# A change to a kernel

A Trainium2 kernel in Tile for eight cores. Each change is traced through the code before it is run; then its result is given, and at the end why.

## The inputs

From the reference program:

~~~python
D_MODEL = 2048
BATCH = 1
SEQ = 256
DEPTH = 1
GRID_W = 64
N_DIFF_HEADS = 8
DIFF_QK_DIM = 64
DIFF_V_DIM = 2 * DIFF_QK_DIM
DIFF_QK_COLS = N_DIFF_HEADS * 2 * DIFF_QK_DIM
DIFF_WIDTH = N_DIFF_HEADS * DIFF_V_DIM
Q_BLOCK = 128
N_NA_HEADS = 8
NA_HEAD_DIM = 128
NA_WIDTH = N_NA_HEADS * NA_HEAD_DIM
NA_KR_MAX = 8
NA_KC = 16
NA_SPAN = 2 * NA_KC
IN_COLS = 2 * DIFF_QK_COLS + DIFF_WIDTH + 3 * NA_WIDTH + 2 * D_MODEL
D_FF = 5632
CONV_W = 3
LN_EPS = 1e-5
RMS_EPS = 1e-5
DEEPNORM_ALPHA = (2.0 * DEPTH) ** 0.25
DEEPNORM_BETA = (8.0 * DEPTH) ** -0.25
kernel_name = "hybrid_diffattn_natten_convffn_deepnorm"
_drawn_inputs = setup_float32
def setup_float32(seed: int = 0) -> dict:
    key = jax.random.key(0)
    ks = jax.random.split(key, 21)
    f32 = jnp.float32
    n = lambda k, shape, s: jax.random.normal(k, shape, f32) * s
    L = DEPTH
    return {
        "x": jax.random.normal(ks[0], (BATCH, SEQ, D_MODEL), f32),
        "w_in": n(ks[1], (L, D_MODEL, IN_COLS), D_MODEL ** -0.5),
        "b_in": n(ks[2], (L, IN_COLS), 0.02),
        "lam_q1": n(ks[3], (L, DIFF_QK_DIM), 0.1),
        "lam_k1": n(ks[4], (L, DIFF_QK_DIM), 0.1),
        "lam_q2": n(ks[5], (L, DIFF_QK_DIM), 0.1),
        "lam_k2": n(ks[6], (L, DIFF_QK_DIM), 0.1),
        "subln_g": 1.0 + n(ks[7], (L, DIFF_V_DIM), 0.02),
        "rpb": n(ks[8], (L, N_NA_HEADS, 2 * NA_KR_MAX - 1, 2 * NA_KC - 1), 0.02),
        "w_branch_a": n(ks[9], (L, DIFF_WIDTH, D_MODEL), DIFF_WIDTH ** -0.5),
        "w_branch_b": n(ks[10], (L, NA_WIDTH, D_MODEL), NA_WIDTH ** -0.5),
        "w_out": n(ks[11], (L, D_MODEL, D_MODEL), DEEPNORM_BETA * D_MODEL ** -0.5),
        "ln1_g": 1.0 + n(ks[12], (L, D_MODEL), 0.02),
        "ln1_b": n(ks[13], (L, D_MODEL), 0.02),
        "w_up": n(ks[14], (L, D_MODEL, 2 * D_FF), D_MODEL ** -0.5),
        "conv_w": n(ks[15], (L, CONV_W, 2 * D_FF), CONV_W ** -0.5),
        "conv_b": n(ks[16], (L, 2 * D_FF), 0.02),
        "w_down": n(ks[17], (L, D_FF, D_MODEL), DEEPNORM_BETA * D_FF ** -0.5),
        "ln2_g": 1.0 + n(ks[18], (L, D_MODEL), 0.02),
        "ln2_b": n(ks[19], (L, D_MODEL), 0.02),
    }
def setup_float32(seed=0):
    import zlib
    import numpy as np
    out = dict(_drawn_inputs(seed))
    spreads = {}
    factors = {'lam_q1': 8.0,
     'lam_k1': 6.632,
     'lam_q2': 34.297,
     'lam_k2': 3.084,
     'subln_g': 8.0,
     'rpb': 64.0,
     'ln1_g': 2.77,
     'conv_b': 6.401,
     'ln2_g': 8.067,
     'ln2_b': 8.287,
     'ln1_b': 6.197}
    for name, (base, spread) in spreads.items():
        noise = np.random.default_rng([zlib.crc32(name.encode()), seed]).standard_normal(out[name].shape)
        drawn = base * np.exp(spread * noise) if base else spread * noise
        out[name] = __import__('jax').numpy.asarray(drawn.astype(out[name].dtype))
    for name, factor in factors.items():
        out[name] = (out[name] * factor).astype(out[name].dtype)
    return out
def setup_inputs():
    return {k: jnp.asarray(v).astype(jnp.bfloat16) for k, v in setup_float32(0).items()}
~~~

## The kernel

This version passes the check below.

~~~python
import contextlib
import math
import ml_dtypes
import numpy as np
import concourse.bass as bass
import concourse.tile as tile
from concourse import mybir
F32 = mybir.dt.float32
BF16 = mybir.dt.bfloat16
ACT = mybir.ActivationFunctionType
ALU = mybir.AluOpType
AX = mybir.AxisListType
ALL = ("core_a", "core_b", "hbm")
ALPHA = 2.0 ** 0.25
LAMBDA_INIT = 0.8 - 0.6 * math.exp(0.0)
EPS = 1e-5
SEGS = ((0, 128), (128, 128))
DEPTH = 3
ENGINES = {
    mybir.EngineType.PE,
    mybir.EngineType.DVE,
    mybir.EngineType.Activation,
    mybir.EngineType.Pool,
    mybir.EngineType.SP,
}
GROUPS = [list(range(8))]
def input_shard_spec():
    return {
        "ln1_g": (None, ALL),
        "ln1_b": (None, ALL),
        "w_branch_a": (None, None, ALL),
        "w_branch_b": (None, None, ALL),
        "w_out": (None, None, ALL),
        "w_down": (None, None, ALL),
        "ln2_g": (None, ALL),
        "ln2_b": (None, ALL),
    }
P_SLOPE, P_QSCALE, P_LAM, P_RMS, P_GAIN, P_GAIN1 = 0, 2, 4, 5, 6, 7
def _consts():
    p = np.arange(128)
    ident = np.eye(128)
    q = np.arange(256).reshape(2, 128)
    k = np.arange(256)
    alib = -np.abs(q[:, :, None] - k[None, None, :]).transpose(1, 0, 2).reshape(128, 512)
    c = p % 64
    kc = k % 64
    start = np.clip(c - 8, 0, 48)
    valid = (kc[None, :] >= start[:, None]) & (kc[None, :] < start[:, None] + 16)
    mask = np.where(valid, 0.0, -1e30)
    flip = np.zeros((128, 128))
    for rr in range(2):
        for j in range(64):
            flip[rr * 64 + j, rr * 64 + 63 - j] = 1.0
    tables = np.stack(
        [np.concatenate([alib, 0 * flip], axis=1), np.concatenate([mask, mask, flip], axis=1)]
    )
    par = np.zeros((8, 128, 8))
    for r in range(8):
        kind, i = r % 2, r // 2
        if kind == 0:
            par[r, :, P_SLOPE] = 2.0 ** -(2 * i + 1)
            par[r, :, P_SLOPE + 1] = 2.0 ** -(2 * i + 2)
            par[r, 0:64, P_QSCALE] = 0.125
            par[r, 64:128, P_QSCALE + 1] = 0.125
            par[r, :, P_LAM] = 1.0
            par[r, :, P_RMS] = -0.5
            par[r, :, P_GAIN] = 1.0 - LAMBDA_INIT
        else:
            par[r, :, P_SLOPE : P_SLOPE + 2] = 1.0
            par[r, :, P_QSCALE] = 128.0 ** -0.5
            par[r, :, P_GAIN1] = 1.0
    return ident, tables, par
def kernel(tc: tile.TileContext, ins: dict, outs: list) -> None:
    with tc.manual_schedule(engines=ENGINES):
        _kernel(tc, ins, outs)
def _kernel(tc, ins, outs):
    nc = tc.nc
    out = outs[0]
    PE, V, S, P = nc.tensor, nc.vector, nc.scalar, nc.gpsimd
    def flat(name, offset, ap):
        t = ins[name]
        base = t[tuple(slice(None) for _ in t.shape)]
        return bass.AP(base.tensor, base.offset + offset, ap)
    ident_np, tables_np, par_np = _consts()
    ident_d = nc.inline_tensor(ident_np.astype(ml_dtypes.bfloat16), name="c_ident")
    tables_d = nc.inline_tensor(tables_np.astype(ml_dtypes.bfloat16), name="c_tables")
    par_d = nc.inline_tensor(par_np.astype(np.float32), name="c_par")
    with (
        tc.sbuf_pool(name="sb", bufs=1) as sb,
        tc.psum_pool(name="pp", bufs=8) as pp,
    ):
        early_cm = tc.sbuf_pool(name="early", bufs=1)
        early = early_cm.__enter__()
        def ps(shape, dtype=F32):
            return pp.tile(shape, dtype, tag="ps", name="ps")
        def mm(o, w, r, start, stop):
            PE.matmul(o, w, r, start=start, stop=stop, skip_group_check=True)
        xT = sb.tile([128, 16, 256], BF16, name="xT")
        oh_all = [sb.tile([128, 8, 256], BF16, name=f"oh_all{h}") for h in range(2)]
        y_all = [sb.tile([128, 8, 2, 128], BF16, name=f"y_all{s}") for s in range(2)]
        u_all = sb.tile([128, 2, 8, 2, 129], BF16, name="u_all")
        st_all = sb.tile([8, 2, 2, 256], BF16, name="st_all")
        g_all = sb.tile([128, 5, 8, 256], BF16, name="g_all")
        gt_all = sb.tile([128, 4, 256], BF16, name="gt_all")
        s2_all = [sb.tile([128, 8, 6], F32, name=f"s2_all{s}") for s in range(2)]
        o_all = [sb.tile([128, 8, 256], BF16, name=f"o_all{s}") for s in range(2)]
        ident = sb.tile([128, 128], BF16, name="ident")
        wq = early.tile([128, 16, 256], BF16, name="wq")
        wk_ = early.tile([128, 16, 256], BF16, name="wk_")
        wv = early.tile([128, 16, 256], BF16, name="wv")
        wg = early.tile([128, 2, 16, 256], BF16, name="wg")
        cst = early.tile([128, 640], BF16, name="cst")
        stg = early.tile([8, 128], BF16, name="stg")
        sts = early.tile([5, 128], BF16, name="sts")
        stc = early.tile([128, 128], BF16, name="stc")
        vec = sb.tile([128, 8], F32, name="vec")
        lvec = sb.tile([128, 5], F32, name="lvec")
        cvec = sb.tile([128, 44], F32, name="cvec")
        wa = sb.tile([128, 8, 256], BF16, name="wa")
        wb = sb.tile([128, 8, 256], BF16, name="wb")
        wo = sb.tile([128, 16, 256], BF16, name="wo")
        wu = sb.tile([128, 16, 1472], BF16, name="wu")
        par = sb.tile([128, 8], F32, name="par")
        bv = early.tile([1, 256], BF16, name="bv")
        lamv = early.tile([128, 4, 64], BF16, name="lamv")
        rel = early.tile([128, 2, 2, 256], BF16, name="rel")
        g2 = sb.tile([128, 256], BF16, name="g2")
        b2 = sb.tile([128, 256], BF16, name="b2")
        def mat(name):
            return ins[name][0]
        queue = []
        def load(dst, src, depth=None, after=None):
            i = nc.sync.dma_start(out=dst, in_=src)
            waits = [] if after is None else [after]
            if depth is not None and len(queue) >= depth:
                waits.append(queue[-depth])
            for w in waits:
                tc.add_manual_dep(
                    i.ins, w.ins.name,
                    mybir.DependencyInfo(mybir.DependencyClass.Sync, mybir.DependencyReason.DATA),
                    reason="loads give way to exchanges",
                )
            queue.append(i)
        ones = sb.tile([128, 128], BF16, name="ones")
        onesm = sb.tile([8, 128], BF16, name="onesm")
        epst = sb.tile([128, 1], F32, name="epst")
        onet = sb.tile([128, 1], F32, name="onet")
        xot = sb.tile([128, 2, 256], BF16, name="xot")
        def body(cc, stack):
            sems = list(cc.sems)
            def bcast(dst, src, pat, **how):
                s = sems.pop(0)
                n = cc.remote_dma_broadcast_einops(dst, src, remote_sem=s, repeat=pat, **how)
                cc.wait_inc(s, n, acquire=[dst])
            xf = wg[:, 0].rearrange("p k c -> p (k c)").rearrange("p (t c) -> p t c", t=2)
            x2 = ins["x"][0].rearrange("(t p) c -> p t c", p=128)
            def load_x(c, eng):
                eng.dma_start(out=xf[:, :, c * 512 : (c + 1) * 512], in_=x2[:, :, c * 512 : (c + 1) * 512])
            load_x(0, S)
            S.dma_start(out=ident[:], in_=ident_d[:, :])
            load_x(1, S)
            pid = nc.partition_id()
            kind, pair = pid & 1, pid >> 1
            col0 = kind * 3072 + pair * 256
            S.preload_act_table_set("natural_log_exp_and_others")
            P.memset(stc[:], 0.0)
            V.memset(ones[:], 1.0)
            V.memset(xot[:], 0.0)
            V.memset(onesm[:], 1.0 / 2048.0)
            V.memset(epst[:], EPS)
            V.memset(onet[:], 1.0)
            bi = ins["b_in"]
            w2 = mat("w_in").rearrange("(k p) c -> p k c", p=128)
            def load_qkv(dst, g, ks, after=None):
                for k in ks:
                    load(dst[:, k : k + 4, :], w2[:, k : k + 4, bass.ds(col0 + g * 1024, 256)], after=after)
            def load_gate(g):
                for k in range(0, 16, 4):
                    load(wg[:, g, k : k + 4, :], w2[:, k : k + 4, bass.ds(pid * 256 + 6144 + 2048 * g, 256)])
            load_qkv(wq, 0, (0,))
            load_x(2, nc.sync)
            load_qkv(wq, 0, (4,))
            load_x(3, nc.sync)
            load_qkv(wq, 0, (8, 12))
            for g in range(2):
                P.dma_start(
                    out=stg[2 * g : 2 * g + 2, :],
                    in_=bi[0, bass.ds(col0 + g * 1024, 256)].rearrange("(m c) -> m c", c=128),
                )
            for g in range(2):
                P.dma_start(
                    out=stg[4 + 2 * g : 6 + 2 * g, :],
                    in_=bi[0, bass.ds(pid * 256 + 6144 + 2048 * g, 256)].rearrange("(m c) -> m c", c=128),
                )
            P.dma_start(out=par[:], in_=par_d[bass.ds(pid, 1), :, :].rearrange("o p f -> p (o f)"))
            warm = ps([128, 2, 256])
            for _ in range(6):
                mm(warm[:], ones[:], xot[:], True, True)
            def turn_x(c):
                for half in range(2):
                    px = ps([128, 2, 256], BF16)
                    k0 = 4 * c + 2 * half
                    for k in range(2):
                        for t in range(2):
                            PE.transpose(
                                px[:, k, t * 128 : (t + 1) * 128], xf[:, t, (k0 + k) * 128 : (k0 + k + 1) * 128], ident[:]
                            )
                    (V.tensor_copy, S.copy)[half](xT[:, k0 : k0 + 2, :], px[:])
            P.dma_start(out=sts[0:1, :], in_=ins["subln_g"][0:1, :])
            for j, n in enumerate(("ln1_g", "ln1_b")):
                P.dma_start(out=sts[1 + 2 * j : 3 + 2 * j, :], in_=ins[n][0, :].rearrange("(m c) -> m c", c=128))
            P.dma_start(out=bv[:], in_=bi[0:1, bass.ds(col0 + 2048, 256)])
            for i, n in enumerate(("lam_q1", "lam_k1", "lam_q2", "lam_k2")):
                P.dma_start(out=lamv[:, i, :], in_=flat(n, 0, [[0, 128], [1, 64]]))
            for t in range(4):
                src = ins["conv_w"][0, t, :] if t < 3 else ins["conv_b"][0, :]
                src = src.rearrange("(g c) -> g c", c=5632)
                for g in range(2):
                    P.dma_start(
                        out=stc[11 * t + 5 * g : 11 * t + 5 * g + 5, :],
                        in_=src[g, bass.ds(pid * 704, 640)].rearrange("(i c) -> i c", c=128),
                    )
                    P.dma_start(
                        out=stc[11 * t + 10 : 11 * t + 11, 64 * g : 64 * g + 64],
                        in_=src[g : g + 1, bass.ds(pid * 704 + 640, 64)],
                    )
            P.dma_start(out=g2[:], in_=flat("ln2_g", 0, [[0, 128], [1, 256]]))
            P.dma_start(out=b2[:], in_=flat("ln2_b", 0, [[0, 128], [1, 256]]))
            load_qkv(wk_, 1, range(0, 16, 4))
            load(cst[:], tables_d[bass.ds(kind, 1), :, :].rearrange("o p f -> p (o f)"))
            for h in range(2):
                for t in range(2):
                    for rr in range(2):
                        nc.sync.dma_start(
                            out=rel[rr * 64 : (rr + 1) * 64, h, t, :].rearrange("p (r c) -> p r c", r=4),
                            in_=flat(
                                "rpb", pair * 930 + (h * 465 + (7 - 2 * t - rr) * 31 - 48), [[1, 64], [31, 4], [1, 64]]
                            ),
                        )
                load_qkv(wv, 2, (0, 4) if h == 0 else (8, 12))
            def load_to(dst, n, ks, after=None):
                src = mat(n).rearrange("(k p) c -> p k c", p=128)
                for k in ks:
                    load(dst[:, k : k + 4], src[:, k : k + 4], DEPTH, after)
            wup = mat("w_up").rearrange("(k p) (g c) -> p k g c", p=128, c=5632)
            up_parts = {
                "g0": (0, 0, 256, 0, 4), "v0": (1, 0, 256, 768, 4),
                "g1": (0, 256, 448, 256, 2), "v1": (1, 256, 448, 1024, 2),
            }
            chunks = [(part, k) for part in up_parts for k in range(0, 16, up_parts[part][4])]
            def load_up(n, after, depth=DEPTH):
                for _ in range(min(n, len(chunks))):
                    part, k = chunks.pop(0)
                    g, c0, c1, d0, kk = up_parts[part]
                    load(
                        wu[:, k : k + kk, d0 : d0 + c1], wup[:, k : k + kk, g, bass.ds(pid * 704 + c0, c1)], depth, after
                    )
            tmp_cm = tc.sbuf_pool(name="tmp", bufs=1, reuse_waits="tile")
            tmp = tmp_cm.__enter__()
            def v1(r):
                return vec[:, r : r + 1]
            def qk_mm(pq, w, order):
                for k in order:
                    for h in range(2):
                        mm(pq[:, h, :], w[:, k, h * 128 : (h + 1) * 128], xT[:, k, :], k == 0 and h == 0, k == 15)
            pq = ps([128, 2, 256])
            turn_x(0)
            turn_x(1)
            for c in range(4):
                qk_mm(pq, wq, range(4 * c, 4 * c + 4))
                if c < 2:
                    turn_x(c + 2)
            load_gate(0)
            load_gate(1)
            nc.sync.dma_start(out=xot[:], in_=xT[:, bass.ds(pid * 2, 2), :])
            load_to(wa, "w_branch_a", (0, 4))
            load_to(wb, "w_branch_b", (0, 4))
            load_to(wo, "w_out", (0,))
            pk = [ps([128, 256]) for _ in range(2)]
            for k in range(16):
                mm(pk[0][:], wk_[:, k, 0:128], xT[:, k, :], k == 0, k == 15)
            pvec = ps([128, 8], BF16)
            PE.transpose(pvec[:], stg[:], ident[0:8, 0:8])
            V.tensor_copy(vec[:], pvec[:])
            qz = tmp.tile([128, 2, 2, 256], BF16, name="qz")
            bq1 = tmp.tile([128, 2], F32, name="bq1")
            V.tensor_scalar(bq1[:], vec[:, 0:2], par[:, P_QSCALE + 1 : P_QSCALE + 2], None, ALU.mult)
            for h in range(2):
                V.tensor_scalar(qz[:, h, 0, :], pq[:, h, :], v1(h), par[:, P_QSCALE : P_QSCALE + 1], ALU.add, ALU.mult)
            for h in range(2):
                S.activation(
                    qz[:, h, 1, :], pq[:, h, :], ACT.Identity, bias=bq1[:, h : h + 1],
                    scale=par[:, P_QSCALE + 1 : P_QSCALE + 2],
                )
            slid = tmp.tile([128, 2, 128], BF16, name="slid")
            for h in range(2):
                V.tensor_scalar(slid[:, h, :], ident[:], par[:, P_SLOPE + h : P_SLOPE + h + 1], None, ALU.mult)
            lprod = tmp.tile([128, 2, 64], F32, name="lprod")
            V.tensor_tensor(lprod[:], lamv[:, 0::2, :], lamv[:, 1::2, :], ALU.mult)
            ldot = tmp.tile([128, 2], F32, name="ldot")
            V.tensor_reduce(ldot[:], lprod[:], AX.X, ALU.add)
            lexp = tmp.tile([128, 2], F32, name="lexp")
            S.activation(lexp[:], ldot[:], ACT.Exp)
            nlam = tmp.tile([128, 1], F32, name="nlam")
            V.tensor_scalar(nlam[:], lexp[:, 1:2], lexp[:, 0:1], -LAMBDA_INIT, ALU.subtract, ALU.add)
            V.tensor_tensor(nlam[:], nlam[:], par[:, P_LAM : P_LAM + 1], ALU.mult)
            for k in range(16):
                mm(pk[1][:], wk_[:, k, 128:256], xT[:, k, :], k == 0, k == 15)
            kk_ = [tmp.tile([128, 256], BF16, name=f"kk{h}") for h in range(2)]
            S.activation(kk_[0][:], pk[0][:], ACT.Identity, bias=v1(2))
            V.tensor_scalar(kk_[1][:], pk[1][:], v1(3), None, ALU.add)
            am = [tmp.tile([128, 2, 256], BF16, name=f"am{h}") for h in range(2)]
            held = []
            def normalise(h, t, sm, pe):
                rc = tmp.tile([128, 2], F32, name="rc", bufs=2)
                V.reciprocal(rc[:], sm[:])
                V.tensor_scalar(pe[:, 1, :], pe[:, 1, :], rc[:, 1:2], nlam[:], ALU.mult, ALU.mult)
                V.scalar_tensor_tensor(am[h][:, t, :], pe[:, 0, :], rc[:, 0:1], pe[:, 1, :], ALU.mult, ALU.add)
            for h in range(2):
                for t in range(2):
                    sc = ps([128, 2, 256])
                    mm(
                        sc[:], slid[:, h, :],
                        cst[:, t * 256 : (t + 1) * 256].unsqueeze(1).broadcast_to((128, 2, 256)), True, False,
                    )
                    mm(sc[:, 0, :], cst[:, 512:640], rel[:, h, t, :], False, False)
                    for j in range(2):
                        mm(sc[:, j, :], qz[:, h, j, t * 128 : (t + 1) * 128], kk_[h][:], False, True)
                    nm = tmp.tile([128, 2], F32, name="nm", bufs=4)
                    V.tensor_reduce(nm[:], sc[:], AX.X, ALU.max, negate=True)
                    sm = tmp.tile([128, 2], F32, name="sm", bufs=4)
                    pe = tmp.tile([128, 2, 256], F32, tag="pe", name="pe", bufs=4)
                    for j in range(2):
                        S.activation(
                            pe[:, j, :], sc[:, j, :], ACT.Exp, bias=nm[:, j : j + 1], accum_out=sm[:, j : j + 1]
                        )
                    held.append((h, t, sm, pe))
            for args in held:
                normalise(*args)
            vt = [tmp.tile([128, 256], BF16, name=f"vt{t}") for t in range(2)]
            pv = {}
            def value_mm(t, k0, k1):
                if k0 == 0:
                    pv[t] = ps([128, 256])
                for k in range(k0, k1):
                    mm(pv[t][:], xT[:, k, t * 128 : (t + 1) * 128], wv[:, k, :], k == 0, False)
                if k1 == 16:
                    mm(pv[t][:], ones[0:1, :], bv[:], False, True)
                    S.copy(vt[t][:], pv[t][:])
            value_mm(0, 0, 16)
            value_mm(1, 0, 4)
            pg = {}
            sig = [sb.tile([128, 4, 128], F32, name=f"sig{s}") for s in range(2)]
            def gate_mm(g, s, k0, k1):
                if k0 == 0:
                    pg[g, s] = ps([128, 2, 128])
                for k in range(k0, k1):
                    for m in range(2):
                        mm(
                            pg[g, s][:, m, :], wg[:, g, k, m * 128 : (m + 1) * 128],
                            xT[:, k, s * 128 : (s + 1) * 128], k == 0 and m == 0, k == 15,
                        )
            def sigmoid(g, s):
                zt = tmp.tile([128, 2, 128], F32, name="zt", bufs=2)
                for m in range(2):
                    V.tensor_scalar(zt[:, m, :], pg[g, s][:, m, :], v1(4 + 2 * g + m), -80.0, ALU.add, ALU.max)
                d = sig[s][:, 2 * g : 2 * g + 2, :]
                S.activation(d, zt[:], ACT.Exp, scale=-1.0)
                S.activation(d, d, ACT.Ln, bias=onet[:])
                S.activation(d, d, ACT.Exp, scale=-1.0)
            po = [None, None]
            osq = tmp.tile([128, 2, 256], BF16, name="osq")
            orl = tmp.tile([128, 2, 256], F32, name="orl")
            oh = sb.tile([128, 2, 256], BF16, name="oh")
            def turn(h):
                pt = ps([128, 2, 256], BF16)
                for kt in range(2):
                    for t in range(2):
                        PE.transpose(
                            pt[:, kt, t * 128 : (t + 1) * 128], am[h][:, t, kt * 128 : (kt + 1) * 128], ident[:]
                        )
                aT = tmp.tile([128, 2, 256], BF16, name=f"aT{h}")
                V.tensor_copy(aT[:], pt[:])
                return aT
            def weigh(h, aT):
                po[h] = ps([128, 256])
                for kt in range(2):
                    mm(po[h][:], vt[kt][:, h * 128 : (h + 1) * 128], aT[:, kt, :], kt == 0, kt == 1)
                S.activation(osq[:, h, :], po[h][:], ACT.Square)
            def rms_mm(h):
                mm(pss[:, h, :], ones[:], osq[:, h, :], True, True)
            def rms():
                S.activation(orl[:], pss[:], ACT.Ln, bias=epst[:], scale=1.0 / 128.0)
                S.activation(orl[:], orl[:], ACT.Exp, scale=par[:, P_RMS : P_RMS + 1])
                for h in range(2):
                    i = V.scalar_tensor_tensor(oh[:, h, :], po[h][:], sgl[:], orl[:, h, :], ALU.mult, ALU.mult)
                    bcast(oh_all[h][:], oh[:, h, :], "R p f -> S p R f")
                return i
            aT0 = turn(0)
            value_mm(1, 4, 16)
            aT1 = turn(1)
            weigh(0, aT0)
            gate_mm(0, 0, 0, 2)
            weigh(1, aT1)
            pl = ps([128, 5], BF16)
            PE.transpose(pl[:], sts[:], ident[0:5, 0:5])
            V.tensor_copy(lvec[:], pl[:])
            sgl = sb.tile([128, 1], F32, name="sgl")
            V.tensor_scalar(sgl[:], lvec[:, 0:1], par[:, P_GAIN : P_GAIN + 1], par[:, P_GAIN1 : P_GAIN1 + 1], ALU.mult, ALU.add)
            pss = ps([128, 2, 256])
            rms_mm(0)
            gate_mm(0, 0, 2, 6)
            rms_mm(1)
            mark = rms()
            load_to(wo, "w_out", (4, 8, 12), mark)
            load_up(3, mark, 4)
            gate_mm(0, 0, 6, 16)
            gate_mm(1, 0, 0, 16)
            sigmoid(0, 0)
            gate_mm(0, 1, 0, 16)
            sigmoid(1, 0)
            sigmoid(0, 1)
            gate_mm(1, 1, 0, 4)
            pxm = ps([128, 256])
            for k in range(2):
                mm(pxm[:], ones[:], xT[:, k, :], k == 0, k == 1)
            xa = sb.tile([128, 2, 256], F32, name="xa")
            pab = [ps([128, 2, 2, 128]) for _ in range(2)]
            def branch_mm(s, h):
                for m in range(2):
                    for j in range(2):
                        w = (wa, wb)[j]
                        for i in range(4):
                            mm(
                                pab[s][:, m, j, :], w[:, 2 * i + h, m * 128 : (m + 1) * 128],
                                oh_all[h][:, 2 * i + j, s * 128 : (s + 1) * 128],
                                (h, j, m, i) == (0, 0, 0, 0), h == 1 and i == 3,
                            )
            def branch_out(s):
                ysend = sb.tile([128, 2, 128], BF16, name=f"ysend{s}")
                yt = tmp.tile([128, 2, 2, 128], F32, tag="pe", name="yt", bufs=4)
                sg = sig[s][:].rearrange("p (j m) f -> p m j f", m=2)
                for m in range(2):
                    V.tensor_tensor(yt[:, m], pab[s][:, m], sg[:, m], ALU.mult)
                    i = V.tensor_tensor(ysend[:, m], yt[:, m, 0], yt[:, m, 1], ALU.add)
                bcast(y_all[s][:], ysend[:], "R p m f -> S p R m f")
                return i
            branch_mm(0, 0)
            branch_mm(0, 1)
            load_up(2, branch_out(0), 4)
            gate_mm(1, 1, 4, 16)
            sigmoid(1, 1)
            branch_mm(1, 0)
            branch_mm(1, 1)
            load_up(1, branch_out(1))
            for m in range(2):
                V.scalar_tensor_tensor(xa[:, m, :], pxm[:], -1.0 / 256.0, xot[:, m, :], ALU.mult, ALU.add)
            pcv = ps([128, 128], BF16)
            PE.transpose(pcv[:], stc[:], ident[:])
            V.tensor_copy(cvec[:], pcv[:, 0:44])
            tmp_cm.__exit__(None, None, None)
            early_cm.__exit__(None, None, None)
            late = stack.enter_context(tc.sbuf_pool(name="late", bufs=1, reuse_waits="tile"))
            wk = stack.enter_context(tc.sbuf_pool(name="wk", bufs=2, reuse_waits="tile"))
            wd = late.tile([128, 8, 5, 256], BF16, name="wd")
            wdt = late.tile([128, 4, 256], BF16, name="wdt")
            u = late.tile([128, 2, 256], F32, name="u")
            stsend = sb.tile([1, 2, 2, 256], BF16, name="stsend")
            uqs = []
            for s, (t0, n) in enumerate(SEGS):
                usend = late.tile([128, 2, 129], BF16, name=f"usend{s}")
                uq = late.tile([128, 2, 2, n], BF16, name=f"uq{s}")
                V.tensor_copy(usend[:, :, 128:129], lvec[:, 1 + 2 * s : 3 + 2 * s].unsqueeze(2))
                ph = ps([128, 2, 128])
                for m in range(2):
                    for k in range(16):
                        mm(ph[:, m, :], wo[:, k, m * 128 : (m + 1) * 128], y_all[s][:, k // 2, k % 2, :], k == 0, k == 15)
                us = u[:, :, t0 : t0 + n]
                V.scalar_tensor_tensor(us, xa[:, :, t0 : t0 + n], ALPHA, ph[:], ALU.mult, ALU.add)
                V.tensor_scalar(usend[:, 0, 0:n], u[:, 0, t0 : t0 + n], lvec[:, 1:2], None, ALU.mult)
                mark = S.activation(usend[:, 1, 0:n], u[:, 1, t0 : t0 + n], ACT.Copy, scale=lvec[:, 2:3])
                bcast(u_all[:, s], usend[:], "R p m f -> S p R m f")
                if s == 0:
                    load_up(2, mark, 4)
                V.tensor_copy(uq[:, 0], us)
                S.activation(uq[:, 1], us, ACT.Square)
                uqs.append(uq)
            def stats(s):
                pst = ps([1, 2, 128])
                for m in range(2):
                    mm(pst[:], ones[:, 0:1], uqs[s][:, :, m, :], m == 0, m == 1)
                sl = slice(s * 128, s * 128 + 128)
                V.tensor_copy(stsend[:, 0, :, sl], pst[:])
                return V.tensor_tensor(stsend[:, 1, :, sl], pst[:], stsend[:, 0, :, sl], ALU.subtract)
            stats(0)
            def load_down():
                for i in (0, 1, 5, 2, 3, 4):
                    if i == 5:
                        for q in range(4):
                            load(
                                wdt[:, q, :],
                                flat("w_down", (640 + 16 * q) * 256, [[704 * 256, 8], [256, 16], [1, 256]]), 6,
                            )
                        continue
                    for r in (0, 4):
                        load(
                            wd[:, r : r + 4, i, :],
                            flat("w_down", (r * 704 + i * 128) * 256, [[256, 128], [704 * 256, 4], [1, 256]]), 6,
                        )
            def up_mm(pu, m, s):
                for k in range(16):
                    c = 640 if m == 10 else m * 128 if m < 5 else 128 + m * 128
                    w = wu[:, k, c : c + 128]
                    rhs = u_all[:, :, k // 2, k % 2, :] if s is None else u_all[:, s, k // 2, k % 2, :]
                    o = pu[:] if s is None else pu[:, s, :]
                    mm(o, w, rhs, k == 0, k == 15)
            order = [0, 1, 5, 6, 2, 3, 7, 8, 10, 4, 9]
            NF = 3
            pus = [ps([128, 2, 129]) for _ in range(NF)]
            for i in range(NF):
                up_mm(pus[i], order[i], 0)
                if i == 0:
                    mark = stats(1)
                    load_up(99, mark, 5)
                    load_down()
                    bcast(st_all[:], stsend[:], "R p e j f -> S (R p) e j f")
            up_mm(pus[0], order[0], 1)
            pmv = ps([128, 2, 256])
            for e in range(2):
                mm(pmv[:], onesm[:], st_all[:, e], e == 0, e == 1)
            nmean = late.tile([128, 256], F32, name="nmean")
            V.tensor_scalar(nmean[:], pmv[:, 0, :], -1.0, None, ALU.mult)
            msq = late.tile([128, 256], F32, name="msq")
            S.activation(msq[:], pmv[:, 0, :], ACT.Square)
            rstd = late.tile([128, 256], F32, name="rstd")
            V.tensor_tensor(rstd[:], pmv[:, 1, :], msq[:], ALU.subtract)
            S.activation(rstd[:], rstd[:], ACT.Ln, bias=epst[:])
            S.activation(rstd[:], rstd[:], ACT.Exp, scale=-0.5)
            ag = late.tile([128, 4], F32, name="ag")
            P.tensor_scalar(ag[:], lvec[:, 1:5], ALPHA, None, ALU.mult)
            cs = late.tile([128, 11], F32, name="cs")
            P.tensor_tensor(cs[:], cvec[:, 0:11], cvec[:, 11:22], ALU.add)
            P.tensor_tensor(cs[:], cs[:], cvec[:, 22:33], ALU.add)
            r2 = rstd[:].rearrange("p (s t) -> p s t", s=2)
            nm2 = nmean[:].rearrange("p (s t) -> p s t", s=2)
            glu, todo = {}, []
            g2n = late.tile([128, 256], BF16, name="g2n")
            P.tensor_scalar(g2n[:], g2[:], -1.0, None, ALU.mult)
            x1t = late.tile([128, 2, 256], F32, name="x1t")
            x1a = late.tile([128, 2, 256], BF16, name="x1a")
            def folded(m, pu):
                c12 = wk.tile([128, 2], F32, name="c12", bufs=3)
                S.copy(c12[:], pu[:, :, 128])
                cbx = wk.tile([128, 1], F32, name="cbx", bufs=3)
                S.activation(
                    cbx[:], c12[:, 1:2], ACT.Identity, bias=cvec[:, 33 + m : 34 + m], scale=cs[:, m : m + 1]
                )
                hb = wk.tile([128, 258], F32, name="hb", bufs=3)
                S.mul(hb[:, 0:258:257], c12[:, 1:2].broadcast_to((128, 2)), -1.0)
                return m, pu, c12, cbx, hb
            def shifted(m, pu, c12, cbx, hb):
                hin = hb[:, 1:257]
                V.scalar_tensor_tensor(
                    hin.rearrange("p (s t) -> p s t", s=2), nm2, c12[:, 0:1], pu[:, :, 0:128], ALU.mult, ALU.add
                )
                (V if m == order[-1] else P).tensor_tensor(hin, hin, rstd[:], ALU.mult)
                cx = wk.tile([128, 256], F32, name="cx")
                S.activation(cx[:], hin, ACT.Identity, bias=cbx[:], scale=cvec[:, 11 + m : 12 + m])
                return m, hb, cx
            def gated(m, hb, cx):
                V.scalar_tensor_tensor(cx[:], hb[:, 0:256], cvec[:, m : m + 1], cx[:], ALU.mult, ALU.add)
                cv = wk.tile([128, 256], BF16, name="cv")
                V.scalar_tensor_tensor(cv[:], hb[:, 2:258], cvec[:, 22 + m : 23 + m], cx[:], ALU.mult, ALU.add)
                if m == 10:
                    gl = wk.tile([64, 256], BF16, name="glt", bufs=1)
                    S.activation(gl[:], cv[0:64, :], ACT.Gelu)
                    vv = wk.tile([64, 256], BF16, name="vvt", bufs=1)
                    V.tensor_copy(vv[:], cv[64:128, :])
                    def tail():
                        gts = late.tile([64, 256], BF16, name="gts")
                        V.tensor_tensor(gts[:], gl[:], vv[:], ALU.mult)
                        bcast(gt_all[:], gts[:], "R (q a) f -> S (R a) q f", sizes={"a": 16})
                    todo.append(tail)
                elif m < 5:
                    gl = wk.tile([128, 256], BF16, name="gl", bufs=4)
                    S.activation(gl[:], cv[:], ACT.Gelu)
                    glu[m] = gl
                else:
                    i = m - 5
                    gs = late.tile([128, 256], BF16, name=f"gs{i}")
                    V.tensor_tensor(gs[:], glu[i][:], cv[:], ALU.mult)
                    bcast(g_all[:, i], gs[:], "R p f -> S p R f")
            def step(idx, m):
                if idx < NF:
                    pu = pus[idx]
                    if idx > 0:
                        up_mm(pu, m, 1)
                else:
                    pu = ps([128, 2, 129])
                    up_mm(pu, m, None)
                return folded(m, pu)
            NT = len(order)
            fold, held = step(0, order[0]), None
            S.preload_act_table(ACT.Gelu)
            for idx in range(NT):
                cur = fold
                if idx + 1 < NT:
                    fold = step(idx + 1, order[idx + 1])
                nxt = shifted(*cur)
                while todo:
                    todo.pop(0)()
                if held is not None:
                    gated(*held)
                held = nxt
                if idx in (5, 6):
                    for k in range(8 * idx - 40, 8 * idx - 32, 4):
                        P.tensor_copy(wu[:, k : k + 4, 704:768], wu[:, k : k + 4, 1408:1472])
                if idx in (1, 2, 3, 4):
                    m = (idx - 1) // 2
                    if idx % 2:
                        P.tensor_tensor(x1t[:, m, :], u[:, m, :], nmean[:], ALU.add)
                    else:
                        P.tensor_tensor(x1t[:, m, :], x1t[:, m, :], rstd[:], ALU.mult)
            gated(*held)
            for m in range(2):
                S.activation(
                    x1a[:, m, :], x1t[:, m, :], ACT.Identity, bias=ag[:, 2 + m : 3 + m], scale=ag[:, m : m + 1]
                )
            S.preload_act_table_set("natural_log_exp_and_others")
            pd = [ps([128, 256]) for _ in range(2)]
            def down_mm(s, i):
                t0 = s * 128
                if i == 5:
                    for q in range(4):
                        mm(pd[s][:], gt_all[:, q, t0 : t0 + 128], wdt[:, q, :], False, False)
                else:
                    for r in range(8):
                        mm(pd[s][:], g_all[:, i, r, t0 : t0 + 128], wd[:, r, i, :], i == 0 and r == 0, i == 4 and r == 7)
            def plain(s):
                for m in range(2):
                    mm(pd[s][:, m * 128 : (m + 1) * 128], x1a[:, m, s * 128 : (s + 1) * 128], ident[:], False, False)
            for i in (0, 1, 2, 3, 5):
                down_mm(0, i)
            for i in (0, 1):
                down_mm(1, i)
            plain(0)
            down_mm(0, 4)
            for i in (2, 3, 5):
                down_mm(1, i)
            plain(1)
            down_mm(1, 4)
            def spread(s):
                s2 = late.tile([128, 6], F32, name=f"s2send{s}")
                V.bn_stats(s2[:], pd[s][:])
                bcast(s2_all[s][:], s2[:], "R p f -> S p R f")
                gpt = late.tile([128, 256], F32, name=f"gpt{s}")
                V.tensor_tensor(gpt[:], pd[s][:], g2[:], ALU.mult)
                return gpt
            def finish(s, gpt):
                mv = sb.tile([128, 2], F32, name=f"mv{s}")
                V.bn_aggr(mv[:], s2_all[s][:])
                V.scalar_tensor_tensor(gpt[:], g2n[:], mv[:, 0:1], gpt[:], ALU.mult, ALU.add)
                rs = sb.tile([128, 1], F32, name=f"rs2{s}")
                S.activation(rs[:], mv[:, 1:2], ACT.Ln, bias=epst[:])
                S.activation(rs[:], rs[:], ACT.Exp, scale=-0.5)
                osend = late.tile([128, 256], BF16, name=f"osend{s}")
                V.scalar_tensor_tensor(osend[:], gpt[:], rs[:], b2[:], ALU.mult, ALU.add)
                return osend
            def store(s, p0, p1):
                nc.sync.dma_start(
                    out=out[0, s * 128 + p0 : s * 128 + p1, :], in_=o_all[s][p0:p1].rearrange("p r f -> p (r f)")
                )
            o0 = finish(0, spread(0))
            bcast(o_all[0][0:64], o0[0:64], "R p f -> S p R f")
            p1 = spread(1)
            bcast(o_all[0][64:128], o0[64:128], "R p f -> S p R f")
            for p0 in (0, 64):
                store(0, p0, p0 + 64)
            o1 = finish(1, p1)
            for p0 in (0, 64):
                bcast(o_all[1][p0 : p0 + 64], o1[p0 : p0 + 64], "R p f -> S p R f")
            for p0 in (0, 64):
                store(1, p0, p0 + 64)
        shared = [*oh_all, *y_all, u_all, st_all, g_all, gt_all, *s2_all, *o_all]
        with (
            tc.collective(replica_groups=GROUPS, shared_outs=[t[:] for t in shared], sems=22) as cc,
            contextlib.ExitStack() as stack,
        ):
            body(cc, stack)
~~~

## The check

Each version is built for the chip and then run in the instruction-level simulator with its race detector on. The run must end, and the outputs must be finite and agree with the reference within bounds. A version can fail by a data race, a semaphore race, a deadlock, NaN or inf, wrong values, a read of memory that it has not written, or a refusal by the build. The simulator fills memory that was never written with NaN and refuses most reads of bytes that still belong to an earlier tile. Tile gives a tile its slot at its first write; tiles of one tag take their slots in the order in which the code first writes them, while other ready work may be reordered; a deadlock over slots is found when the kernel is built.

## Change 1, to the kernel above

~~~diff
--- before.py
+++ after.py
@@ -177,22 +177,17 @@
             def load_gate(g):
                 for k in range(0, 16, 4):
                     load(wg[:, g, k : k + 4, :], w2[:, k : k + 4, bass.ds(pid * 256 + 6144 + 2048 * g, 256)])
+            for r0, c0, step in ((0, col0, 1024), (4, pid * 256 + 6144, 2048)):
+                S.dma_start(
+                    out=stg[r0 : r0 + 4, :],
+                    in_=flat("b_in", c0, [[step, 2], [128, 2], [1, 128]]),
+                )
+            S.dma_start(out=par[:], in_=par_d[bass.ds(pid, 1), :, :].rearrange("o p f -> p (o f)"))
             load_qkv(wq, 0, (0,))
             load_x(2, nc.sync)
             load_qkv(wq, 0, (4,))
             load_x(3, nc.sync)
             load_qkv(wq, 0, (8, 12))
-            for g in range(2):
-                P.dma_start(
-                    out=stg[2 * g : 2 * g + 2, :],
-                    in_=bi[0, bass.ds(col0 + g * 1024, 256)].rearrange("(m c) -> m c", c=128),
-                )
-            for g in range(2):
-                P.dma_start(
-                    out=stg[4 + 2 * g : 6 + 2 * g, :],
-                    in_=bi[0, bass.ds(pid * 256 + 6144 + 2048 * g, 256)].rearrange("(m c) -> m c", c=128),
-                )
-            P.dma_start(out=par[:], in_=par_d[bass.ds(pid, 1), :, :].rearrange("o p f -> p (o f)"))
             warm = ps([128, 2, 256])
             for _ in range(6):
                 mm(warm[:], ones[:], xot[:], True, True)
@@ -276,9 +271,6 @@
             load_to(wa, "w_branch_a", (0, 4))
             load_to(wb, "w_branch_b", (0, 4))
             load_to(wo, "w_out", (0,))
-            pk = [ps([128, 256]) for _ in range(2)]
-            for k in range(16):
-                mm(pk[0][:], wk_[:, k, 0:128], xT[:, k, :], k == 0, k == 15)
             pvec = ps([128, 8], BF16)
             PE.transpose(pvec[:], stg[:], ident[0:8, 0:8])
             V.tensor_copy(vec[:], pvec[:])
@@ -295,15 +287,9 @@
             slid = tmp.tile([128, 2, 128], BF16, name="slid")
             for h in range(2):
                 V.tensor_scalar(slid[:, h, :], ident[:], par[:, P_SLOPE + h : P_SLOPE + h + 1], None, ALU.mult)
-            lprod = tmp.tile([128, 2, 64], F32, name="lprod")
-            V.tensor_tensor(lprod[:], lamv[:, 0::2, :], lamv[:, 1::2, :], ALU.mult)
-            ldot = tmp.tile([128, 2], F32, name="ldot")
-            V.tensor_reduce(ldot[:], lprod[:], AX.X, ALU.add)
-            lexp = tmp.tile([128, 2], F32, name="lexp")
-            S.activation(lexp[:], ldot[:], ACT.Exp)
-            nlam = tmp.tile([128, 1], F32, name="nlam")
-            V.tensor_scalar(nlam[:], lexp[:, 1:2], lexp[:, 0:1], -LAMBDA_INIT, ALU.subtract, ALU.add)
-            V.tensor_tensor(nlam[:], nlam[:], par[:, P_LAM : P_LAM + 1], ALU.mult)
+            pk = [ps([128, 256]) for _ in range(2)]
+            for k in range(16):
+                mm(pk[0][:], wk_[:, k, 0:128], xT[:, k, :], k == 0, k == 15)
             for k in range(16):
                 mm(pk[1][:], wk_[:, k, 128:256], xT[:, k, :], k == 0, k == 15)
             kk_ = [tmp.tile([128, 256], BF16, name=f"kk{h}") for h in range(2)]
@@ -335,6 +321,16 @@
                             pe[:, j, :], sc[:, j, :], ACT.Exp, bias=nm[:, j : j + 1], accum_out=sm[:, j : j + 1]
                         )
                     held.append((h, t, sm, pe))
+                if h == 0:
+                    lprod = tmp.tile([128, 2, 64], F32, name="lprod")
+                    V.tensor_tensor(lprod[:], lamv[:, 0::2, :], lamv[:, 1::2, :], ALU.mult)
+                    ldot = tmp.tile([128, 2], F32, name="ldot")
+                    V.tensor_reduce(ldot[:], lprod[:], AX.X, ALU.add)
+                    lexp = tmp.tile([128, 2], F32, name="lexp")
+                    S.activation(lexp[:], ldot[:], ACT.Exp)
+                    nlam = tmp.tile([128, 1], F32, name="nlam")
+                    V.tensor_scalar(nlam[:], lexp[:, 1:2], lexp[:, 0:1], -LAMBDA_INIT, ALU.subtract, ALU.add)
+                    V.tensor_tensor(nlam[:], nlam[:], par[:, P_LAM : P_LAM + 1], ALU.mult)
             for args in held:
                 normalise(*args)
             vt = [tmp.tile([128, 256], BF16, name=f"vt{t}") for t in range(2)]
@@ -447,12 +443,12 @@
                 return i
             branch_mm(0, 0)
             branch_mm(0, 1)
-            load_up(2, branch_out(0), 4)
+            load_up(3, branch_out(0), 4)
             gate_mm(1, 1, 4, 16)
             sigmoid(1, 1)
             branch_mm(1, 0)
             branch_mm(1, 1)
-            load_up(1, branch_out(1))
+            mark = branch_out(1)
             for m in range(2):
                 V.scalar_tensor_tensor(xa[:, m, :], pxm[:], -1.0 / 256.0, xot[:, m, :], ALU.mult, ALU.add)
             pcv = ps([128, 128], BF16)
@@ -480,8 +476,7 @@
                 V.tensor_scalar(usend[:, 0, 0:n], u[:, 0, t0 : t0 + n], lvec[:, 1:2], None, ALU.mult)
                 mark = S.activation(usend[:, 1, 0:n], u[:, 1, t0 : t0 + n], ACT.Copy, scale=lvec[:, 2:3])
                 bcast(u_all[:, s], usend[:], "R p m f -> S p R m f")
-                if s == 0:
-                    load_up(2, mark, 4)
+                load_up(2 - s, mark, 4)
                 V.tensor_copy(uq[:, 0], us)
                 S.activation(uq[:, 1], us, ACT.Square)
                 uqs.append(uq)
@@ -499,13 +494,13 @@
                         for q in range(4):
                             load(
                                 wdt[:, q, :],
-                                flat("w_down", (640 + 16 * q) * 256, [[704 * 256, 8], [256, 16], [1, 256]]), 6,
+                                flat("w_down", (640 + 16 * q) * 256, [[704 * 256, 8], [256, 16], [1, 256]]), DEPTH,
                             )
                         continue
                     for r in (0, 4):
                         load(
                             wd[:, r : r + 4, i, :],
-                            flat("w_down", (r * 704 + i * 128) * 256, [[256, 128], [704 * 256, 4], [1, 256]]), 6,
+                            flat("w_down", (r * 704 + i * 128) * 256, [[256, 128], [704 * 256, 4], [1, 256]]), DEPTH,
                         )
             def up_mm(pu, m, s):
                 for k in range(16):
@@ -514,7 +509,7 @@
                     rhs = u_all[:, :, k // 2, k % 2, :] if s is None else u_all[:, s, k // 2, k % 2, :]
                     o = pu[:] if s is None else pu[:, s, :]
                     mm(o, w, rhs, k == 0, k == 15)
-            order = [0, 1, 5, 6, 2, 3, 7, 8, 10, 4, 9]
+            order = [0, 1, 5, 6, 2, 3, 7, 8, 4, 10, 9]
             NF = 3
             pus = [ps([128, 2, 129]) for _ in range(NF)]
             for i in range(NF):
@@ -621,6 +616,8 @@
                         P.tensor_tensor(x1t[:, m, :], u[:, m, :], nmean[:], ALU.add)
                     else:
                         P.tensor_tensor(x1t[:, m, :], x1t[:, m, :], rstd[:], ALU.mult)
+            while todo:
+                todo.pop(0)()
             gated(*held)
             for m in range(2):
                 S.activation(
@@ -639,16 +636,14 @@
             def plain(s):
                 for m in range(2):
                     mm(pd[s][:, m * 128 : (m + 1) * 128], x1a[:, m, s * 128 : (s + 1) * 128], ident[:], False, False)
-            for i in (0, 1, 2, 3, 5):
-                down_mm(0, i)
-            for i in (0, 1):
-                down_mm(1, i)
-            plain(0)
-            down_mm(0, 4)
-            for i in (2, 3, 5):
-                down_mm(1, i)
-            plain(1)
-            down_mm(1, 4)
+            for s in range(2):
+                for i in (0, 1):
+                    down_mm(s, i)
+            for s in range(2):
+                for i in (2, 3, 5):
+                    down_mm(s, i)
+                plain(s)
+                down_mm(s, 4)
             def spread(s):
                 s2 = late.tile([128, 6], F32, name=f"s2send{s}")
                 V.bn_stats(s2[:], pd[s][:])
@@ -671,9 +666,9 @@
                     out=out[0, s * 128 + p0 : s * 128 + p1, :], in_=o_all[s][p0:p1].rearrange("p r f -> p (r f)")
                 )
             o0 = finish(0, spread(0))
-            bcast(o_all[0][0:64], o0[0:64], "R p f -> S p R f")
+            for p0 in (0, 64):
+                bcast(o_all[0][p0 : p0 + 64], o0[p0 : p0 + 64], "R p f -> S p R f")
             p1 = spread(1)
-            bcast(o_all[0][64:128], o0[64:128], "R p f -> S p R f")
             for p0 in (0, 64):
                 store(0, p0, p0 + 64)
             o1 = finish(1, p1)
~~~

### Trace

1. The diff, hunk by hunk.
 - `stg` is filled by two Activation-queue DMAs from three-dim patterns, and `par` moves to that queue; the five Pool DMAs go.
 - `pk` and its first 16 matmuls move after the `qz` and `slid` work (PSUM tag `ps`).
 - The `nlam` chain moves inside the score loop, under `if h == 0`.
 - `load_up` counts become 3, 3, 2, 1, then the rest. The depth in `load_down` goes from 6 to 3.
 - `order` swaps 10 and 4, and a drain of `todo` follows the loop.
 - The `down_mm` order is regrouped, and both halves of `o_all[0]` are sent before `spread(1)`.

2. `stg` values. Row r0+2g+m must hold `b_in[c0 + g*step + 128*m + c]`. The new pattern `[[step, 2], [128, 2], [1, 128]]` walks g, m, c in that order into four rows. For r0=0, step 1024: row 3 is col0+1024+128, as before. For r0=4, step 2048: row 7 is pid*256+6144+2048+128, as before. The largest index is 7*256+6144+2048+255 = 10239, and `IN_COLS` is 2048+1024+3072+4096 = 10240, so it stays inside.

3. Is a destination [4, 128] against a source [2, 2, 128] legal? The `wdt` load has the same form: `wdt[:, q, :]` is [128, 256] and its source is [8, 16, 256], with steps 704*256 and 256 that do not merge. The SBUF side here still names rows through dim 0 alone. A run-time offset in `flat` also occurs for `rpb` (`pair * 930 + ...`). The Trainium skill states that DMAs from ACT are HWDGE like those from SP, and HWDGE forbids casts: `stg` and `b_in` are both bf16, `par` and `par_d` both float32. No cast arises. The ACT queue now uses `pid`; `nc.partition_id()` is taken just above these lines, unbound to an engine. How its register reaches ACT is not printed.

4. Who reads `stg` and `par` first? `PE.transpose(pvec[:], stg[:], ident[0:8, 0:8])` and `V.tensor_scalar(bq1...)`. Both tiles are written earlier in the code, by DMAs whose completion Tile tracks. All eight `stg` rows are written, 0..3 and 4..7. `bi` is still needed for `bv` and is still defined. On ACT, the new DMAs sit between the table preload and the first `S.copy` of `turn_x`; they wait on nothing computed later.

5. PSUM slots. First writes used to run `pq`, `pk[0]`, `pvec`, `pk[1]`, `sc`...; now `pq`, `pvec`, `pk[0]`, `pk[1]`, `sc`. Can eight slots jam? `pq` is freed by the four `qz` instructions, which need `vec` (from `pvec`) and `par`, both earlier. `pvec` is freed by one copy. `pk` is freed by the `kk_` writes, which need `vec`. The four `sc` tiles are freed by their Exp reads. Of these tiles `pq` waits on a later one, `pvec`, which takes another of the eight slots, so these slots come free.

6. `nlam`. Its only reader is `normalise`, called through `held` after both h trips. At h=0 the block runs after t=1; at h=1 it is skipped; then the four `normalise` calls read it. `lamv` and `par` are loaded before. The writer precedes the reader in every case, and `lexp` needs only `ldot`.

7. `load_up` counts. `chunks` has 4 (g0) + 4 (v0) + 8 (g1) + 8 (v1) = 24. Now 3+3+2+1 = 9 are issued before `load_up(99, ...)`, against 8 before; 15 remain. Can the SP queue cycle? The ninth waits on the s=1 `mark`, which needs `y_all[1]` and `wo`; the `wo` loads are ahead of it in the queue. `up_mm(pus[0], 0, 0)` needs g0, the first four. m=5 needs v0, chunks 5 to 8, all ahead of the `stats(1)` mark. `stats(1)` needs `uqs[1]`, which no later load feeds. Every manual edge points backwards.

8. Depth 3 in `load_down` makes each load wait for `queue[-3]`, an earlier load, instead of `queue[-6]`. The wait is tighter and still backwards; destinations and the pool-release waits are unchanged.

9. `order = [0, 1, 5, 6, 2, 3, 7, 8, 4, 10, 9]`. `gated` runs one trip late. Trip idx=1 gates 0; idx=3 gates 5 with `glu[0]`; idx=9 gates 4, whose `gl` is the fifth in 4 buffers and takes the slot `glu[0]` freed at idx=3. The last call gates 9 with `glu[4]`, set at idx=9. For m=10 at idx=10, `todo` gains `tail` after that trip's drain. Is `tail` then lost? The new `while todo` after the loop runs it, before `gated(*held)`. So the exchanges keep the order gs3, gts, gs4, and `gt_all` is written.

10. The m=10 weights. `up_mm` for 10 reads `wu[:, k, 640:768]`; columns 704..767 come from the Pool copies at idx 5 (k 0..7) and idx 6 (k 8..15). Position 10 is now idx 9, whose `step` is called at idx=8, after both. m=4 reads 512..639 from g1 and needs no copy. `order[-1]` is still 9. The rotating `hb`, `c12` and `cx` tiles see the same number of trips.

11. `down_mm`. `pd[0]` gets 0, 1, then later 2, 3, 5, plain, 4; `pd[1]` the same. Each blk occurs once per s. The start is i=0, r=0, the first write of that tile; the stop is i=4, r=7, the last. Could the interleave clear partial sums? The skill says a first matmul clears bits over its own 2 KiB bank, and the two tiles occupy separate banks, so each start touches only its own group.

12. `o_all[0]`. Both halves read `o0`, complete after `finish(0, ...)`. Each `bcast` pops its own semaphore: 2 oh, 2 y, 2 u, 1 st, 5 g, 1 gt, 2 s2, 4 o = 19 of 22, unchanged. Destinations 0:64 and 64:128 are disjoint. Every core sends each part before needing the peers' copy, and `spread(1)` needs only `pd[1]` and `g2`. The program is the same on all cores, so on each the sends come before that need and no cycle forms.

13. Weighing. No changed line yields a certain or possible fault. The riskiest access is the merged `stg` load on the ACT queue; its index algebra matches and the `wdt` load has the same shape form. What remains is the unseen register handling on ACT. The forecast is a pass.

Verdict before the run: it passes the check (chance of passing: 88 in 100).

### Result

The version passed the check.

## Why change 1 passed

A near version read memory that it had not written, or went out of bounds:

~~~text
concourse.bass_interp.WorkerFailure: Worker process crashed during simulation: 1 (exit code 1), 2 (exit code 1), 3 (exit code 1), 4 (exit code 1), 5 (exit code 1), 6 (exit code 1), 7 (exit code 1), 8 (exit code 1)
Worker 1 raised ValueError: stg_124: access pattern [[256, 2], [1, 256]] at element offset 0, with 2-byte elements, spans bytes [0, 512) of each partition, counted from the tensor's first byte there, but the tensor's bytes there are [0, 256). On trn2 a run past the end does not wrap into the next partition: it lands on whatever is allocated after the tensor in the same one. Keep the access inside the tensor, or allocate one tensor that covers the whole range
[cut]
~~~

From that version to this one:

~~~diff
--- before.py
+++ after.py
@@ -180,5 +180,5 @@
             for r0, c0, step in ((0, col0, 1024), (4, pid * 256 + 6144, 2048)):
                 S.dma_start(
-                    out=stg[r0 : r0 + 4, :].rearrange("(g m) c -> g m c", m=2),
+                    out=stg[r0 : r0 + 4, :],
                     in_=flat("b_in", c0, [[step, 2], [128, 2], [1, 128]]),
                 )
@@ -617,4 +617,6 @@
                     else:
                         P.tensor_tensor(x1t[:, m, :], x1t[:, m, :], rstd[:], ALU.mult)
+            while todo:
+                todo.pop(0)()
             gated(*held)
             for m in range(2):
~~~

The place where it could most easily have broken is the merged bias load. Its destination is `out=stg[r0 : r0 + 4, :]`, against the source `[[step, 2], [128, 2], [1, 128]]`. The source walks group, half and column in the same order as the four rows, so row r0+2g+m receives the right 128 values, and the SBUF side reaches all four rows through its leading dimension.

The near version wrote `.rearrange("(g m) c -> g m c", m=2)` on that destination. Its second dimension then stepped one whole row of 128 elements, and with the columns this became the `[[256, 2], [1, 256]]` of the message: bytes 0 to 512 of each partition, where `stg` has 256. The rule comes from the message and from the Trainium skill's DMA rules: partitions are taken from dim 0 only, and a run past the row stays in its partition.

The drain added after the loop prevents a second fault. With m=10 second to last in `order`, its `tail` is appended at trip idx=10, after that trip's `while todo`, so without the new lines `gt_all` would not be sent. The near version lacks them too, but it stopped on `stg`; that effect is not run.

The trace in hindsight. The forecast was right. Steps 2 and 3 decided it: the index algebra, and the remark that the SBUF side "still names rows through dim 0 alone". Step 9 found the drain that keeps `tail`. Recounting 10239, 24 chunks with 9 issued and 15 left, idx 8 to 10, and 19 of 22 semaphores gives the same numbers.

Step 3 rested on an unprinted line for how `pid` reaches the Activation queue; the pass settles that the build and the simulator accept it. It says nothing about a chip.

To carry over. When several small DMAs are merged into one, check that the SBUF side steps partitions only in its leading dimension and put the regrouping on the DRAM side. When an item that defers work moves later in a loop, check that a drain still follows its append.
